# A change to a kernel

A Trainium2 kernel in raw Bass. Each change is traced through the code before it is run; then its result is given, and at the end why.

## The inputs

From the reference program:

~~~python
D_MODEL = 1024
BATCH = 1
SEQ = 1024
DEPTH = 1
D_MIX = D_MODEL
A_HEADS = 8
A_HEAD_DIM = 64
D_A = A_HEADS * A_HEAD_DIM
B_GROUPS = 8
B_GROUP_DIM = 64
D_B = B_GROUPS * B_GROUP_DIM
D_IN = 2 * D_A + D_B
CHUNK = 128
N_EXPERTS = 64
TOP_K = 8
N_EXPERT_GROUPS = 8
TOPK_GROUPS = 4
D_EXPERT = 256
D_SHARED = 256
ROUTED_SCALE = 2.5
EXPERT_BLOCK = 128
EPS = 1e-6
kernel_name = "hybrid_sgu_fnet_moe_encoder"
_drawn_inputs = setup_inputs
def setup_inputs(seed: int = 0) -> dict:
    key = jax.random.key(seed)
    ks = jax.random.split(key, 22)
    f32 = jnp.float32
    L = DEPTH
    def nrm(k, shape, scale):
        return jax.random.normal(k, shape, f32) * scale
    return {
        "x": jax.random.normal(ks[0], (BATCH, SEQ, D_MODEL), f32),
        "norm1_g": 1.0 + nrm(ks[1], (L, D_MODEL), 0.01),
        "w_in": nrm(ks[2], (L, D_MODEL, D_IN), D_MODEL ** -0.5),
        "sgu_ln_g": 1.0 + nrm(ks[3], (L, D_A), 0.01),
        "sgu_ln_b": nrm(ks[4], (L, D_A), 0.02),
        "w_spatial": nrm(ks[5], (L, A_HEADS, CHUNK, CHUNK), CHUNK ** -0.5),
        "b_spatial": 1.0 + nrm(ks[6], (L, A_HEADS, CHUNK), 0.01),
        "out_norm_a_g": 1.0 + nrm(ks[7], (L, D_A), 0.01),
        "out_norm_b_g": 1.0 + nrm(ks[8], (L, D_B), 0.01),
        "w_out": nrm(ks[9], (L, D_MIX, D_MODEL), D_MIX ** -0.5),
        "norm2_g": 1.0 + nrm(ks[10], (L, D_MODEL), 0.01),
        "w_router": nrm(ks[11], (L, D_MODEL, N_EXPERTS), D_MODEL ** -0.5),
        "router_bias": nrm(ks[12], (L, N_EXPERTS), 0.01),
        "w_gate": nrm(ks[13], (L, N_EXPERTS, D_MODEL, D_EXPERT), D_MODEL ** -0.5),
        "w_up": nrm(ks[14], (L, N_EXPERTS, D_MODEL, D_EXPERT), D_MODEL ** -0.5),
        "w_down": nrm(ks[15], (L, N_EXPERTS, D_EXPERT, D_MODEL), D_EXPERT ** -0.5),
        "ws_gate": nrm(ks[16], (L, D_MODEL, D_SHARED), D_MODEL ** -0.5),
        "ws_up": nrm(ks[17], (L, D_MODEL, D_SHARED), D_MODEL ** -0.5),
        "ws_down": nrm(ks[18], (L, D_SHARED, D_MODEL), D_SHARED ** -0.5),
        "final_norm_g": 1.0 + nrm(ks[19], (D_MODEL,), 0.01),
    }
def setup_inputs(seed=0):
    import zlib
    import numpy as np
    out = dict(_drawn_inputs(seed))
    spreads = {}
    factors = {}
    for name, (base, spread) in spreads.items():
        noise = np.random.default_rng([zlib.crc32(name.encode()), seed]).standard_normal(out[name].shape)
        drawn = base * np.exp(spread * noise) if base else spread * noise
        out[name] = __import__('jax').numpy.asarray(drawn.astype(out[name].dtype))
    for name, factor in factors.items():
        out[name] = (out[name] * factor).astype(out[name].dtype)
    return out
~~~

## The kernel

This version passes the check below. Parts that the changes do not touch are left out, as marked.

~~~python
from contextlib import ExitStack
import concourse.bass as bass
from concourse import mybir
P = 128
D = 1024
S = 1024
NC = S // P
KD = D // P
DA = 512
NH = 8
HD = DA // NH
NE = 64
# ... lines 13 to 16 left out
F = 256
KF = F // P
# ... lines 19 to 21 left out
NITEM = (S * TOPK) // P + NE
TAB = NITEM + 8
# ... lines 24 to 27 left out
TURN = 3
GU_PARTS = 4
ALU = mybir.AluOpType
ACT = mybir.ActivationFunctionType
AX = mybir.AxisListType
# ... lines 33 to 36 left out
I32 = mybir.dt.int32
U32 = mybir.dt.uint32
R8 = 0.5 ** 0.5
def build(nc, x, g1, w_in, ln_g, ln_b, wsT, bsT, ga, gb, w_out, g2, w_router, rbias, wg, wu, wd,
          sg, su, sd, dft_pos, dft_ch, gf, out, hn_d, y_d):
    ctx = ExitStack()
    with ctx:
        top = [nc.sbuf_base]
        def place(name, shape, dt, at=None):
            size = 2 if dt in (BF16, F16) else 4
            n = size
            for s in shape[1:]:
                n *= s
            n = (n + 31) // 32 * 32
            if at is None:
                at = top[0]
                top[0] += n
            return nc.alloc_sbuf_tensor_at(name, shape, dt, offset=at)
        base0 = top[0] = (top[0] + 63) // 64 * 64
        KB = 1024
# ... lines 57 to 64 left out
        R_AT = D_AT + 8 * KB
# ... lines 66 to 89 left out
        hsT = place("hsT", [P, KF, S], F32, S_AT)
        dpos = place("dpos", [P, 2, 8, P], F32, D_AT)
        sd_w = place("sd_w", [P, KF, D], F32, D_AT)
# ... lines 93 to 99 left out
        mark = place("mark", [P, 2, TOPK, TAB], F16, R_AT + 6 * KB + 256)
        count_row = place("count_row", [P, TAB], F16, R_AT + 10 * KB + 768)
        copy_row = place("copy_row", [P, TAB], F32, R_AT + 11 * KB + 320)
        token = place("token", [P, NC], F32, R_AT + 11 * KB + 896)
        raw_gu = place("raw_gu", [P, 2, 2, KD, F], F32, U_AT)
        raw_dn = place("raw_dn", [P, 2, KF, D], F32, Z_AT)
        w_gu = place("w_gu", [P, 2, 2, 2, KD, F], F32R, X_AT)
        w_dn = place("w_dn", [P, 2, 2, KF, D], F32R, W_AT)
        s_tmp = place("s_tmp", [P, 2, 512], F32, W_AT + 24 * KB)
        Xg = place("Xg", [P, TURN, GATED], F32, W_AT + 32 * KB)
        xTh = place("xTh", [P, KD, P], F32R, R_AT)
        ob = place("ob", [P, TURN, D], F32, S_AT)
        xTl = place("xTl", [P, KD, P], F32R, R_AT + 4 * KB)
        g2_row = place("g2_row", [P, D], F32)
        idx_all = place("idx_all", [P, TAB], I32, top[0] - 4 * KB)
        row_all = place("row_all", [P, TAB], I32, top[0] - 3 * KB)
        le = place("le", [P, 4, NE], F32, top[0] - 2 * KB)
# ... lines 117 to 122 left out
        hTh = place("hTh", [P, KF, P], F32R, C_AT + 2 * KB)
        wsp = place("wsp", [P, NH, P], F32)
        M_AT = top[0] - 4 * KB
        rt_b = place("rt_b", [P, NC, NE], F32, M_AT + KB)
        slot8 = place("slot8", [P, NC, TOPK], F32, M_AT)
        item_i = place("item_i", [P, NC, TOPK], I32, M_AT + 256)
        item8 = place("item8", [P, NC, TOPK], F32, M_AT + 512)
        place8 = place("place8", [P, NC, TOPK], F32, M_AT + 768)
        m8 = place("m8", [P, 2, NG, 8], F32, M_AT)
        geq = place("geq", [P, 2, NG, TOPG], F32, M_AT + 512)
# ... lines 133 to 138 stand in the diff
        bsp = place("bsp", [P, NH], F32)
        ident = place("ident", [P, P], F32)
        wr_sb = place("wr_sb", [P, KD, NE], F32)
        hTl = place("hTl", [P, KF, P], F32R, top[0] - 2 * KB)
        rb_row = place("rb_row", [P, NE], F32)
        tri = place("tri", [P, P], BF16)
        triI = place("triI", [NE, NE], BF16)
        ones = place("ones", [P, P], BF16)
# ... lines 147 to 151 left out
        gidxf = place("gidxf", [P, NC, TOPG], F32)
        gi = place("gi", [P, NG], F32)
        gm = place("gm", [P, NC, NG], F32)
        gsum = place("gsum", [P, NC], F32)
        grec = place("grec", [P, NC], F32)
        pidx = place("pidx", [P, 1], F32)
        dump = place("dump", [P, 1], F32)
# ... lines 159 to 165 stand in the diff
        gate = place("gate", [P, TURN], F32)
        zero = place("zero", [P, P], F32)
        idxg = place("idxg", [P, TURN], I32)
        idxs = place("idxs", [P, TURN], I32)
        assert top[0] <= nc.sbuf_usable_end, (top[0], nc.sbuf_usable_end)
        gf_row = place("gf_row", [P, D], F32, R_AT + 8 * KB)
        ya_in = place("ya_in", [P, NC, D], F32, U_AT)
        yb_in = [place("yb_in0", [P, NC // 2, D], F32, Z_AT), place("yb_in1", [P, NC // 2, D], F32, T_AT)]
        yc_in = place("yc_in", [P, NC, D], F32, X_AT)
        ps = [ctx.enter_context(nc.psum_tensor(f"ps{i}", [P, 512], F32)) for i in range(6)]
        ps_out = ctx.enter_context(nc.psum_tensor("ps_out", [P, 1024], F32))
        ps += [ps_out[:, 0:512], ps_out[:, 512:1024]]
        def sem(name):
            return ctx.enter_context(nc.semaphore(name))
        s_x = [sem(f"rows_in{c}") for c in range(NC)]
        s_wi = [sem(f"w_in_uv_in{k}") for k in range(KD)]
        s_g1, s_wib, s_small, s_dft = sem("g1_in"), sem("w_in_b_in"), sem("small_in"), sem("dft_in")
        s_wo_in, s_sh_in, s_sd_in, s_gf = sem("w_out_in"), sem("shared_in"), sem("shared_down_in"), sem("gf_in")
        s_lr, s_eps = sem("v_rstd"), sem("eps_added")
        s_cst, s_mk, s_info = sem("consts_ready"), sem("const_made"), sem("table_rows")
        s_sq, s_r1, s_xs, s_t1, s_t1a, s_t1d = (sem(n) for n in (
            "sq1", "rstd1", "xn_rows", "xn_tr", "xn_evac_act", "xn_evac_dve"))
        s_za, s_ge, s_ln, s_vp, s_zb, s_ze = (sem(n) for n in (
            "za_done", "gelu_done", "ln_step", "v_ready", "zb_done", "zT_ready"))
        s_wih, s_wil, s_xth, s_xtl = (sem(n) for n in ("w_in_high", "w_in_rest", "xT_high", "xT_rest"))
        s_sg, s_ya, s_sqa, s_ra, s_yn, s_ta, s_tae = (sem(n) for n in (
            "sgu_done", "ya_ready", "sqa", "rstda", "ya_normed", "ya_tr", "ya_evac"))
        s_bf, s_v, s_va, s_vd, s_y, s_sqb, s_rb, s_yb, s_tb, s_tbe = (sem(n) for n in (
            "butterfly", "V_done", "V_evac_act", "V_evac_dve", "Y_done", "sqb", "rstdb", "yb_ready", "yb_tr",
            "yb_evac"))
        s_wo, s_hx, s_sq2, s_r2, s_hn, s_t3, s_t3a, s_t3d, s_rt, s_sc = (sem(n) for n in (
            "w_out_done", "h_ready", "sq2", "rstd2", "hn_rows", "hn_tr", "hn_evac_act", "hn_evac_dve", "router_done",
            "scores_ready"))
        s_woh, s_wol, s_ch, s_cl = (sem(n) for n in ("w_out_high", "w_out_rest", "cat_high", "cat_rest"))
        s_hst = [sem(f"hn_stored{i}") for i in range(2)]
        s_q, s_ssi, s_hm, s_sdn, s_y0, s_dz = (sem(n) for n in (
# ... lines 202 to 207 stand in the diff
        s_pick, s_table, s_idx, s_gt, s_gi = (sem(n) for n in (
            "pick_ready", "table_chunk_done", "index_tables", "gate_kept", "gather_column"))
        s_ga = [sem(f"rows_gathered{u}") for u in range(TURN)]
        s_tr, s_xa, s_xd, s_gu, s_si, s_h, s_ht, s_he = (sem(n) for n in (
            "x_tr", "xT_act", "xT_dve", "gate_up", "silu", "h_rows", "h_tr", "hT_ready"))
        s_dn, s_oa, s_turn = sem("down_done"), sem("out_act"), sem("pool_turn")
        s_add = [sem(f"rows_added{u}") for u in range(TURN)]
        s_gu_in = [sem(f"gate_up_in{i}") for i in range(2)]
        s_dn_in = [sem(f"down_in{i}") for i in range(2)]
        s_rg, s_rd, s_turn_sp = sem("gate_up_landed"), sem("down_landed"), sem("sp_turn")
        s_hg, s_lg, s_hd, s_ld, s_hl = (sem(n) for n in ("gu_high", "gu_rest", "down_high", "down_rest", "hT_rest"))
        s_yl = [sem(f"y_last_in{c}") for c in range(NC)]
        s_both, s_sum = sem("copies_summed"), sem("last_copy_summed")
        s_sqf, s_rf, s_of, s_ost = sem("sqf"), sem("rstdf"), sem("out_rows"), sem("out_stored")
# ... lines 222 to 230 left out
        spread = lambda ap, n: ap.rearrange("(a n) -> a n", a=1).to_broadcast([P, n])
        def load_gu(eng, e, at):
            eng.dma_start(raw_gu[:, at, 0, :, :], wg[e].rearrange("(p k) f -> p k f", k=KD)).then_inc(s_gu_in[at], 16)
            eng.dma_start(raw_gu[:, at, 1, :, :], wu[e].rearrange("(p k) f -> p k f", k=KD)).then_inc(s_gu_in[at], 16)
        def load_dn(eng, e, at):
            eng.dma_start(raw_dn[:, at, :, :], wd[e].rearrange("(k p) d -> p k d", p=P)).then_inc(s_dn_in[at], 16)
        def gu_part(t, at, m):
            v = t[:, bass.ds(at, 1), m // 2, (m % 2) * 4:(m % 2) * 4 + 4, :]
            return v.rearrange("p a k f -> p (a k) f")
        def turns(eng):
            return eng.value_load(ends[0:1, 0:1], min_val=NE // TURN, max_val=(NITEM + 1) // TURN)
        def last_turn(eng):
            return eng.value_load(ends[0:1, 1:2], min_val=NE // TURN - 1, max_val=(NITEM + 1) // TURN - 1)
        def last_item(eng):
            return eng.value_load(ends[0:1, 2:3], min_val=NE - 1, max_val=NITEM)
        def look(eng, row, i, top_val):
            return eng.value_load(tab[row:row + 1, bass.ds(i, 1)], min_val=0, max_val=top_val)
# ... lines 248 to 251 left out
        def _(sp):
# ... lines 253 to 272 left out
            sp.dma_start(dump_flat, zero[:, None, :].to_broadcast([P, KD, P])).then_inc(s_dz, 16)
            sp.dma_start(y23_flat, zero[:, None, :].to_broadcast([P, 2 * (ROWS // P) * KD, P])).then_inc(s_zst, 16)
# ... lines 275 to 280 left out
            sp.dma_start(w_out_sb[:, :, :], w_out.rearrange("(k p) d -> p k d", p=P)).then_inc(s_wo_in, 16)
            sp.wait_ge(s_v, 8)
            sp.dma_start(sgu_w[:, 0, :, :], sg.rearrange("(p k) f -> p k f", k=KD)).then_inc(s_sh_in, 16)
            sp.dma_start(sgu_w[:, 1, :, :], su.rearrange("(p k) f -> p k f", k=KD)).then_inc(s_sh_in, 16)
            sp.wait_ge(s_y, 8)
            sp.dma_start(sd_w[:, :, :], sd.rearrange("(k p) d -> p k d", p=P)).then_inc(s_sd_in, 16)
            for c in range(NC):
# ... lines 288 to 312 stand in the diff
            def dn_landed(at, fills):
                sp.wait_ge(s_dn_in[at], fills * 16)
                sp.sem_inc(s_rd, 1)
            gu_landed(0, 1)
            dn_landed(1, 1)
            def store_y0(c):
# ... lines 319 to 322 left out
            load_next_gu(2, 1)
# ... lines 324 to 327 left out
            with sp.Fori(1, NE // 2 - 1) as t:
                load_next_gu(t * 2 + 1, 0)
                gu_landed(1, t + 1)
                load_next_dn(t * 2, 1)
                dn_landed(0, t)
                load_next_gu(t * 2 + 2, 1)
                gu_landed(0, t + 1)
                load_next_dn(t * 2 + 1, 0)
                dn_landed(1, t + 1)
            load_next_gu(NE - 1, 0)
            gu_landed(1, NE // 2)
            load_next_dn(NE - 2, 1)
            dn_landed(0, NE // 2 - 1)
            gu_landed(0, NE // 2)
            load_next_dn(NE - 1, 0)
            dn_landed(1, NE // 2)
            dn_landed(0, NE // 2)
            sp.wait_ge(s_hg, NE * GU_PARTS)
            sp.sem_inc(s_turn_sp, 1)
            sp.wait_ge(s_lg, NE * GU_PARTS)
            sp.sem_inc(s_turn_sp, 1)
            sp.wait_ge(s_hd, NE * KF)
            sp.sem_inc(s_turn_sp, 1)
            sp.wait_ge(s_ld, NE * KF)
            sp.sem_inc(s_turn_sp, 1)
            before_last = last_turn(sp)
            for u in range(TURN):
                sp.wait_ge(s_add[u], before_last * 16)
                sp.sem_inc(s_turn_sp, 1)
# ... lines 357 to 362 left out
            sp.sem_inc(s_turn_sp, 1)
# ... lines 364 to 366 left out
            for u in range(TURN):
                sp.wait_ge(s_add[u], n * 16)
                sp.sem_inc(s_turn_sp, 1)
# ... lines 370 to 376 left out
        def _(pe):
            def turn_rows(src, banks, count=KD):
                for k in range(count):
                    last = pe.transpose(ps[banks[k // 4]][:, (k % 4) * P:(k % 4 + 1) * P], src[:, k:D:KD], ident[:, :])
# ... lines 381 to 477 left out
            def turn_b(s0):
# ... lines 479 to 481 left out
                for k in range(4):
                    tr = pe.transpose(ps[6 + s0 % 2][:, k * P:(k + 1) * P], yb[:, s0, k * P:(k + 1) * P], ident[:, :])
# ... lines 484 to 531 left out
            def s_gate_up(q, j):
                th, ft = q // 2, q % 2
                if q >= 2 and j == 0:
                    pe.wait_ge(s_hm, q - 1)
                for k in range(KD):
                    mm = pe.matmul(ps[2 * (q % 2) + j][:, :], sgu_w[:, j, k, ft * P:(ft + 1) * P],
                                   T[:, k, th * 512:(th + 1) * 512], start=(k == 0), stop=(k == KD - 1))
                if j == 1:
                    mm.then_inc(s_q, 1)
            def s_down(c):
                if c >= 2:
                    pe.wait_ge(s_y0, c - 1)
                for half, bank in enumerate(((0, 4), (6, 7))[c % 2]):
                    for k in range(KF):
                        mm = pe.matmul(ps[bank][:, :], hsT[:, k, c * P:(c + 1) * P],
                                       sd_w[:, k, half * 512:(half + 1) * 512], start=(k == 0), stop=(k == KF - 1))
                mm.then_inc(s_sdn, 1)
            def table(c):
                pe.wait_ge(s_pick, c + 1)
                for k in range(TOPK):
                    mm = pe.matmul(ps[5][:, 0:TAB], pick[:, c % 2, k, :], mark[:, c % 2, k, :],
                                   start=(c == 0 and k == 0), stop=(c == NC - 1 and k == TOPK - 1))
                mm.then_inc(s_table, 1)
# ... lines 555 to 558 left out
            s_gate_up(0, 0)
            pe.wait_ge(s_mask, 1)
            pe.wait_ge(s_sc, NC)
            flat = mask[:, :, :].rearrange("p c e -> p (c e)")
            pe.matmul(ps[4][:, :], tri[:, :], flat, start=True, stop=True)
            for d in range(1, NC):
                mm = pe.matmul(ps[4][:, d * NE:], ones[:, :], flat[:, 0:(NC - d) * NE], start=False, stop=True,
                               skip_group_check=True)
            for c in range(NC):
# ... lines 568 to 591 stand in the diff
            def gate_up(i, e, at):
                pe.wait_ge(s_hg, (e + 1) * GU_PARTS)
                pe.wait_ge(s_lg, (e + 1) * GU_PARTS)
                pe.wait_ge(s_xd, 2 * i + 2)
                for k in range(KD):
                    for x_, part in ((xTh, 0), (xTh, 1), (xTl, 0)):
                        mm = pe.matmul(ps[3][:, :], x_[:, k, :], w_gu[:, bass.ds(at, 1), part, :, k, :],
                                       start=(k == 0 and part == 0 and x_ is xTh), stop=(k == KD - 1 and x_ is xTl))
                mm.then_inc(s_gu, 1)
            def down(i, e, at, first=False):
                pe.wait_ge(s_hd, (e + 1) * 2)
                pe.wait_ge(s_ld, (e + 1) * 2)
# ... lines 604 to 606 left out
                for half in range(2):
                    for k in range(KF):
                        for h_, part in ((hTh, 0), (hTh, 1), (hTl, 0)):
                            mm = pe.matmul(ps[6 + half][:, :], h_[:, k, :],
                                           w_dn[:, bass.ds(at, 1), part, k, half * 512:(half + 1) * 512],
                                           start=(k == 0 and part == 0 and h_ is hTh), stop=(k == KF - 1 and h_ is hTl))
                mm.then_inc(s_dn, 1)
            def turn_h(i):
                pe.wait_ge(s_h, i + 1)
                for k in range(KF):
                    tr = pe.transpose(ps[5][:, k * P:(k + 1) * P], hh[:, k * P:(k + 1) * P], ident[:, :])
                tr.then_inc(s_ht, 1)
            def expert(i):
                e = look(pe, 0, i, NE - 1)
                return e, place_of(pe, e)
            def item(i, u, turn, now, before):
                turn_item((u + 1) % TURN, turn + 1 if u + 1 < TURN else turn + 2)
                if before:
                    down(i - 1, *before, first=isinstance(i, int) and i == 1)
                after_this = expert(i + 1)
                turn_h(i)
                gate_up(i + 1, *after_this)
                return after_this
            def turn_of_items(turn, before):
                now = expert(turn * TURN)
                for u in range(TURN):
                    now, before = item(turn * TURN + u, u, turn, now, before), now
                return before
# ... lines 635 to 644 stand in the diff
            turn_of_items(0, None)
            last = last_item(pe)
            with pe.Fori(1, turns(pe)) as t:
                turn_of_items(t, expert(t * TURN - 1))
            down(last, *expert(last))
        @block.scalar
        def _(act):
# ... lines 652 to 761 left out
            def split_gu(at, parts):
                for m in parts:
                    act.activation(gu_part(w_gu[:, :, 0, :, :, :], at, m), gu_part(raw_gu, at, m), ACT.Copy).then_inc(s_hg, 1)
            def split_dn(at):
                for k in range(KF):
                    act.activation(w_dn[:, bass.ds(at, 1), 0, k, :], raw_dn[:, bass.ds(at, 1), k, :],
                                   ACT.Copy).then_inc(s_hd, 1)
# ... lines 769 to 813 left out
            act.wait_ge(s_tab, 1)
# ... lines 815 to 830 left out
        def _(dv):
            def norm_x(c):
# ... lines 833 to 837 left out
                dv.scalar_tensor_tensor(out=rows[:, c % 2, :], in0=x_ring[:, c % 2, :], scalar=rs[:, 0, c:c + 1],
                                        in1=g1_row[:, :], op0=ALU.mult, op1=ALU.mult).then_inc(s_xs, 1)
# ... lines 840 to 843 left out
            def norm_v(c):
# ... lines 845 to 849 left out
                dv.tensor_scalar(v_sb[:, c, :], v_sb[:, c, :], bag[:, c, 0:1], vr[:, c:c + 1], ALU.subtract,
                                 ALU.mult).then_inc(s_ln, 1)
            def rest_x(c):
# ... lines 853 to 855 left out
                dv.tensor_tensor(xt_rest[:, c % 2, :, :], T[:, :, c * P:(c + 1) * P],
                                 xt_high[:, c % 2, :, :].bitcast(F32), ALU.subtract).then_inc(s_xtl, 1)
            norm_x(0)
            norm_x(1)
            for c in range(NC):
                evac_x(c)
                rest_x(c)
                if c == 0:
                    for k in range(KD):
                        dv.wait_ge(s_wih, k + 1)
                        dv.tensor_tensor(w_in_rest[:, k, 0:2 * DA], w_in_sb[:, k, 0:2 * DA],
                                         w_in_high[:, k, :].bitcast(F32), ALU.subtract).then_inc(s_wil, 1)
# ... lines 868 to 873 left out
            for h in range(NH):
                dv.wait_ge(s_sg, h + 1)
                heads = u_sb[:, :, h * HD:(h + 1) * HD]
                dv.scalar_tensor_tensor(out=heads, in0=ps[(0, 1, 6, 7)[h % 4]][:, :].rearrange(
                    "p (c d) -> p c d", c=NC), scalar=bsp[:, h:h + 1], in1=heads, op0=ALU.add,
                    op1=ALU.mult).then_inc(s_ya, 1)
            for c in range(NC):
                dv.wait_ge(s_ra, c + 1)
                dv.scalar_tensor_tensor(out=u_sb[:, c, :], in0=u_sb[:, c, :], scalar=rs[:, 1, c:c + 1],
                                        in1=ga_row[:, :], op0=ALU.mult, op1=ALU.mult).then_inc(s_yn, 1)
# ... lines 884 to 892 left out
            for et in range(4):
                dv.wait_ge(s_ze, 5 + et)
                near, far = zT[:, et, 0:512], zT[:, et, 512:1024]
                fly(dv.tensor_tensor(a[:, et, :], near, far, ALU.add),
                    dv.tensor_tensor(b[:, et, :], near, far, ALU.subtract))
                fly(dv.tensor_tensor(dif[:, et, :], b[:, et, 128:256], b[:, et, 384:512], ALU.subtract),
                    dv.tensor_tensor(tot[:, et, :], b[:, et, 128:256], b[:, et, 384:512], ALU.add))
            fly(dv.tensor_tensor(U[:, 4:6, :, :], pair4(a[:, :, 0:256]), pair4(a[:, :, 256:512]), ALU.subtract),
                dv.tensor_tensor(U[:, 6:8, :, :], pair4(a[:, :, 0:256]), pair4(a[:, :, 256:512]), ALU.add))
            fly(dv.tensor_tensor(U[:, 0, :, :], U[:, 6, :, :], U[:, 7, :, :], ALU.add),
                dv.tensor_tensor(U[:, 1, :, :], U[:, 6, :, :], U[:, 7, :, :], ALU.subtract))
            fly(*(dv.scalar_tensor_tensor(out=U[:, j + im, :, :], in0=part, scalar=r, in1=b[:, :, 256 * im:256 * im + 128],
                                          op0=ALU.mult, op1=ALU.add)
                  for j, r in ((2, R8), (6, -R8)) for im, part in ((0, dif), (1, tot))))
            assert steps[0] == BUTTERFLY
            for s0 in range(NC + 1):
# ... lines 909 to 914 left out
                if s0 >= 1:
                    dv.wait_ge(s_rb, s0)
                    dv.scalar_tensor_tensor(out=yb[:, s0 - 1, :], in0=ps[(s0 - 1) % 2][:, :],
                                            scalar=rs[:, 2, s0 - 1:s0], in1=gb_row[:, :], op0=ALU.mult,
                                            op1=ALU.mult).then_inc(s_yb, 1)
                    k = s0 - 1
                    dv.wait_ge(s_woh, k + 1)
                    dv.tensor_tensor(w_out_rest[:, k, :], w_out_sb[:, k, :], w_out_high[k // 4][:, k % 4, :].bitcast(F32),
                                     ALU.subtract).then_inc(s_wol, 1)
            def rest_cat(c):
# ... lines 925 to 927 left out
                dv.tensor_tensor(cat_rest[:, c % 2, :, :], T[:, :, c * P:(c + 1) * P],
                                 cat_high[:, c % 2, :, :].bitcast(F32), ALU.subtract).then_inc(s_cl, 1)
            count = [0]
            def step(ins):
                count[0] += 1
                ins.then_inc(s_rv, 1)
                dv.wait_ge(s_rv, count[0])
            def many(instructions):
                for ins in instructions:
                    count[0] += 1
                    ins.then_inc(s_rv, 1)
                dv.wait_ge(s_rv, count[0])
            def shared_h(q):
                dv.wait_ge(s_ssi, q + 1)
                dv.tensor_tensor(hsT[:, q % 2, (q // 2) * 512:(q // 2 + 1) * 512], s_tmp[:, q % 2, :],
                                 ps[2 * (q % 2) + 1][:, :], ALU.mult).then_inc(s_hm, 1)
            def rest_gu(at, e, parts):
                for m in parts:
                    dv.wait_ge(s_hg, e * GU_PARTS + m + 1)
                    dv.tensor_tensor(gu_part(w_gu[:, :, 1, :, :, :], at, m), gu_part(raw_gu, at, m),
                                     gu_part(w_gu[:, :, 0, :, :, :], at, m).bitcast(F32), ALU.subtract).then_inc(s_lg, 1)
            def rest_dn(at, e):
                for k in range(KF):
                    dv.wait_ge(s_hd, e * KF + k + 1)
                    dv.tensor_tensor(w_dn[:, bass.ds(at, 1), 1, k, :], raw_dn[:, bass.ds(at, 1), k, :],
                                     w_dn[:, bass.ds(at, 1), 0, k, :].bitcast(F32), ALU.subtract).then_inc(s_ld, 1)
            wide = [P, NC, NE]
            def route(c):
                dv.wait_ge(s_sc, c + 1)
                r = c % 2
                step(dv.tensor_tensor(rt_a[:, c, :], scores[:, c, :], rb_row[:, :], ALU.add))
                many(dv.max(m8[:, r, g, :], rt_a[:, c, g * GE:(g + 1) * GE]) for g in range(NG))
                step(dv.tensor_tensor(gs[:, c, :], m8[:, r, :, 0], m8[:, r, :, 1], ALU.add))
# ... lines 961 to 963 left out
                step(dv.tensor_tensor(geq[:, r, :, :], gidxf[:, c:c + 1, :].to_broadcast([P, NG, TOPG]),
                                      gi[:, :, None].to_broadcast([P, NG, TOPG]), ALU.is_equal))
                step(dv.tensor_reduce(gm[:, c, :], geq[:, r, :, :], AX.X, ALU.max))
                step(dv.tensor_scalar(gs[:, c, :], gm[:, c, :], 1.0, BIG, ALU.subtract, ALU.mult))
                by_group = lambda t: t[:, c, :].rearrange("p (g e) -> p g e", g=NG)
                step(dv.tensor_tensor(by_group(rt_b), by_group(rt_a), gs[:, c, :, None].to_broadcast([P, NG, GE]),
                                      ALU.add))
# ... lines 971 to 976 left out
            for c in range(NC + 1):
                if c < NC:
                    dv.wait_ge(s_wo, c + 1)
                    dv.wait_ge(s_x[c], 32)
                    for half in range(2):
                        piece = xh[:, c, half * 512:(half + 1) * 512]
                        dv.tensor_tensor(piece, ps[2 * (c % 2) + half][:, :], piece, ALU.add).then_inc(s_hx, 1)
# ... lines 984 to 989 left out
                if c < NC:
# ... lines 991 to 994 left out
                    dv.scalar_tensor_tensor(out=rows[:, c % 2, :], in0=xh[:, c, :], scalar=rs[:, 3, c:c + 1],
                                            in1=g2_row[:, :], op0=ALU.mult, op1=ALU.mult).then_inc(s_hn, 1)
                if 2 <= c:
                    route(c - 2)
            route(NC - 1)
            dv.sem_inc(s_mask, 1)
            step(dv.tensor_tensor(rt_a[:, :, :], scores[:, :, :], mask[:, :, :], ALU.mult))
            step(dv.tensor_reduce(gsum[:, :], rt_a[:, :, :], AX.X, ALU.add))
            step(dv.reciprocal(grec[:, :], gsum[:, :]))
# ... lines 1004 to 1038 stand in the diff
            many(dv.max(slot8[:, c, :], rt_b[:, c, :]) for c in range(NC))
            step(dv.tensor_scalar(item_i[:, :, :], slot8[:, :, :], 1.0 / P, 0.5 + 0.5 / P, ALU.mult, ALU.subtract))
# ... lines 1041 to 1052 stand in the diff
                marks = [dv.tensor_scalar(mark[:, c % 2, k, :], count_row[:, :], item8[:, c, k:k + 1], token[:, c:c + 1],
                                          ALU.is_equal, ALU.mult) for k in range(TOPK)]
                picks = [dv.tensor_scalar(pick[:, c % 2, k, :], count_row[:, 1:P + 1], place8[:, c, k:k + 1], None,
                                          ALU.is_equal) for k in range(TOPK)]
                many(marks + picks)
                dv.sem_inc(s_pick, 1)
            slot_marks(0)
            slot_marks(1)
            shared_h(1)
            for c in range(2, NC):
                slot_marks(c)
                if c == 5:
# ... lines 1065 to 1075 stand in the diff
                after(dv, s_ht, i)
                dv.scalar_tensor_tensor(out=hh[:, :], in0=hs[:, :], scalar=gate[:, u:u + 1],
                                        in1=ps[3][:, F:2 * F], op0=ALU.mult, op1=ALU.mult).then_inc(s_h, 1)
            def rest_xT(i):
                for half in range(2):
                    dv.wait_ge(s_xa, 2 * i + half + 1)
                    part = slice(half * 4, half * 4 + 4)
                    dv.tensor_tensor(xTl[:, part, :], ps[1 + half][:, :].rearrange("p (k t) -> p k t", k=4),
                                     xTh[:, part, :].bitcast(F32), ALU.subtract).then_inc(s_xd, 1)
            def rest_h(i):
                dv.wait_ge(s_he, i + 1)
                dv.tensor_tensor(hTl[:, :, :], ps[5][:, 0:KF * P].rearrange("p (k t) -> p k t", k=KF),
                                 hTh[:, :, :].bitcast(F32), ALU.subtract).then_inc(s_hl, 1)
            def expert(i):
                both = look(dv, 1, i, 2 * NE - 1)
# ... lines 1091 to 1104 left out
            def turn_of_items(turn):
                coming = expert(turn * TURN + 1)
                for u in range(TURN):
                    coming = item(turn * TURN + u, u, coming)
            def y0(c):
                dv.wait_ge(s_sdn, c + 1)
                for half, bank in enumerate(((0, 4), (6, 7))[c % 2]):
                    piece = xh[:, c, half * 512:(half + 1) * 512]
                    ins = dv.tensor_tensor(piece, ps[bank][:, :], piece, ALU.add)
                ins.then_inc(s_y0, 1)
            dv.wait_ge(s_tab, 1)
            second = expert(1)
            for c in range(NC):
                y0(c)
                if c < GU_PARTS:
# ... lines 1120 to 1125 left out
            with dv.If(second[0] > 0):
                rest_gu(second[2], second[1], range(GU_PARTS))
# ... lines 1128 to 1130 left out
            def both_copies(c):
                dv.wait_ge(s_x[c], 64)
                dv.tensor_tensor(ya_in[:, c, :], ya_in[:, c, :], yb_in[c // 4][:, c % 4, :], ALU.add).then_inc(s_both, 1)
            def last_copy(c):
                dv.wait_ge(s_both, c + 1)
                dv.wait_ge(s_yl[c], 16)
                dv.tensor_tensor(ya_in[:, c, :], ya_in[:, c, :], yc_in[:, c, :], ALU.add).then_inc(s_sum, 1)
# ... lines 1138 to 1142 left out
            for c in range(NC):
# ... lines 1144 to 1146 left out
                dv.scalar_tensor_tensor(out=ya_in[:, c, :], in0=ya_in[:, c, :], scalar=rs[:, 4, c:c + 1],
                                        in1=gf_row[:, :], op0=ALU.mult, op1=ALU.mult).then_inc(s_of, 1)
        @block.gpsimd
        def _(gp):
# ... lines 1151 to 1154 left out
            make(gp.memset(ident[:, :], 0.0))
            make(gp.memset(tri[:, :], 1.0))
            make(gp.memset(triI[:, :], 1.0))
            make(gp.memset(ones[:, :], 1.0))
            make(gp.memset(nch[:, 0:1], 1.0))
            make(gp.memset(tab[:, :], 0))
# ... lines 1161 to 1163 left out
            make(gp.iota(pidx[:, :], pattern=[[1, 1]], base=0, channel_multiplier=1, allow_small_or_imprecise_dtypes=True))
            make(gp.iota(dump[:, :], pattern=[[1, 1]], base=S, channel_multiplier=1, allow_small_or_imprecise_dtypes=True))
            gp.wait_ge(s_mk, made[0])
            make(gp.affine_select(out=ident[:, :], in_=ident[:, :], compare_op=ALU.not_equal, fill=1.0, base=0,
                                  pattern=[[-1, P]], channel_multiplier=1))
            make(gp.affine_select(out=tri[:, :], in_=tri[:, :], compare_op=ALU.is_gt, fill=0.0, base=0,
                                  pattern=[[1, P]], channel_multiplier=-1))
            make(gp.affine_select(out=triI[:, :], in_=triI[:, :], compare_op=ALU.is_ge, fill=0.0, base=0,
                                  pattern=[[1, NE]], channel_multiplier=-1))
            gp.wait_ge(s_mk, made[0])
            gp.sem_inc(s_cst, 1)
            roots = [0]
            def inverse_root(dst, src, done):
                roots[0] += 1
                gp.tensor_scalar(dst, src, EPS, None, ALU.add).then_inc(s_eps, 1)
# ... lines 1179 to 1185 left out
            for step_ in range(NC + 1):
# ... lines 1187 to 1196 left out
                gp.tensor_tensor(v_sb[:, c, :], v_sb[:, c, :], lng_row[:, :], ALU.mult).then_inc(s_vp, 1)
                gp.wait_ge(s_vp, 2 * c + 1)
                gp.tensor_tensor(v_sb[:, c, :], v_sb[:, c, :], lnb_row[:, :], ALU.add).then_inc(s_vp, 1)
# ... lines 1200 to 1204 left out
            gp.iota(count_row[:, :], pattern=[[1, TAB]], base=0, channel_multiplier=0,
                    allow_small_or_imprecise_dtypes=True).then_inc(s_info, 1)
            gp.iota(copy_row[:, :], pattern=[[0, TAB // 2], [ROWS, 2]], base=0, channel_multiplier=0,
                    allow_small_or_imprecise_dtypes=True).then_inc(s_info, 1)
            gp.iota(token[:, :], pattern=[[P, NC]], base=-FAR, channel_multiplier=1,
                    allow_small_or_imprecise_dtypes=True).then_inc(s_info, 1)
            for c in range(NC):
                rstd(3, c, s_sq2, s_r2)
            top_row = gp.to_reg(S - 1)
            top_dump = gp.to_reg(3 * ROWS - 1)
            def gather(i, u):
                gp.tensor_copy(idxg[:, u:u + 1], idx_all[:, bass.ds(i, 1)]).then_inc(s_gi, 1)
                gp.wait_ge(s_gi, i + 1)
                gp.sem_inc(s_turn, 1)
                gp.indirect_dma_start(out=Xg[:, u, :], out_offset=None, in_=hn_d[:, :],
# ... lines 1220 to 1226 stand in the diff
                gp.tensor_copy(gate[:, u:u + 1], Xg[:, u, bass.ds(e + D, 1)]).then_inc(s_gt, 1)
                gp.wait_ge(s_gt, i + 1)
            def add_rows(i, u, turn, same_copy=False):
                after(gp, s_add[u], 16 * turn)
                gp.sem_inc(s_turn, 1)
                gp.tensor_copy(idxs[:, u:u + 1], row_all[:, bass.ds(i, 1)]).then_inc(s_sc_col, 1)
                gp.wait_ge(s_sc_col, i + 1)
                gp.sem_inc(s_turn, 1)
# ... lines 1235 to 1241 left out
                gp.sem_inc(s_turn, 1)
                gp.indirect_dma_start(out=y_d[:, :], out_offset=bass.IndirectOffsetOnAxis(ap=idxs[:, u:u + 1], axis=0),
                                      in_=ob[:, u, :], in_offset=None, compute_op=ALU.add,
                                      bounds_check=top_dump).then_inc(s_add[u], 16)
            def item(i, u, turn, same_copy=False):
                keep_gate(i + 1, (u + 1) % TURN)
                gather(i + 1 + TURN, (u + 1) % TURN)
                if not (isinstance(i, int) and i == 0):
                    add_rows(i - 1, (u - 1) % TURN, turn if u else turn - 1, same_copy and u > 0)
            def turn_of_items(turn, same_copy=False):
                for u in range(TURN):
                    item(turn * TURN + u, u, turn, same_copy)
# ... lines 1254 to 1256 left out
            gp.wait_ge(s_tab, 1)
# ... lines 1258 to 1260 left out
            for i in range(TURN):
                gather(i, i)
            keep_gate(0, 0)
            gather(TURN, 0)
# ... lines 1265 to 1271 left out
            two_less = gp.value_load(ends[0:1, 4:5], min_val=NE // TURN - 2, max_val=(NITEM + 1) // TURN - 2)
            turn_of_items(two_less + 1, same_copy=True)
            add_rows(last, TURN - 1, turn, same_copy=True)
# ... lines 1275 to 1316 left out
~~~

## The check

Each version is built for the chip and then run in the instruction-level simulator with its race detector on. The run must end, and the outputs must be finite and agree with the reference within bounds. A version can fail by a data race, a semaphore race, a deadlock, NaN or inf, wrong values, a read of memory that it has not written, or a refusal by the build. The simulator fills memory that was never written with NaN and refuses most reads of bytes that still belong to an earlier tile.

## Change 1, to the kernel above

~~~diff
--- before.py
+++ after.py
@@ -133,6 +133,8 @@
         gs = place("gs", [P, NC, NG], F32, M_AT + 768)
         gtop = place("gtop", [P, NC, 8], F32, M_AT + 3 * KB)
         gidx = place("gidx", [P, NC, 8], U32, M_AT + 3 * KB + 256)
+        key_t = place("key_t", [NE, 4, NE], F32, M_AT)
+        multi = place("multi", [NE, P], BF16, M_AT + 3 * KB + 768)
         late_row = place("late_row", [P, TAB], F32, M_AT + 3 * KB)
         etop = place("etop", [P, NC, 8], F32, M_AT + 3 * KB + 512)
         junk = place("junk", [P, D], BF16)
@@ -159,7 +161,11 @@
         nch = place("nch", [NE, 1 + MAXCH], F32)
         nchb = place("nchb", [NE, P], BF16)
         cols = place("cols", [P, 12], F32)
-        tab = place("tab", [2, TAB], I32)
+        tab = place("tab", [3, TAB], I32)
+        identb = place("identb", [NE, NE], BF16)
+        upto = place("upto", [NE, NE], BF16)
+        kinds = place("kinds", [NE, 4], F32)
+        pidx1 = place("pidx1", [P, 1], F32)
         ends = place("ends", [P, 8], I32)
         late = place("late", [P, 1], F32)
         mhalf = place("mhalf", [P, 1], F32)
@@ -202,6 +208,7 @@
             "shared_gu", "shared_silu", "shared_h", "shared_down", "y0_ready", "dump_zeroed"))
         s_yst = [sem("y0_stored_low"), sem("y0_stored_high")]
         s_mask, s_chunks, s_cols = sem("mask_ready"), sem("chunks_ready"), sem("item_cols_ready")
+        s_kinds = sem("kinds_ready")
         s_rv, s_pm, s_tab = sem("routing_step"), sem("routing_matmul"), sem("tables_ready")
         s_gates, s_gst, s_zst = sem("gates_ready"), sem("gates_stored"), sem("second_copy_zeroed")
         s_sc_col = sem("scatter_column")
@@ -288,25 +295,27 @@
                 sp.wait_ge(s_hn, c + 1)
                 sp.dma_start(hn_v[c, :, 0:D], rows[:, c % 2, :]).then_inc(s_hst[c % 2], 16)
             sp.wait_ge(s_wo, NC)
-            for e in range(2):
-                load_gu(sp, e, 1 - e)
-                load_dn(sp, e, 1 - e)
             sp.wait_ge(s_gates, 1)
             sp.dma_start(gates_v[:, :, D:], rt_a[:, :, :]).then_inc(s_gst, 16)
+            sp.wait_ge(s_tab, 1)
+            for j in range(2):
+                e = look(sp, 2, j, NE - 1)
+                load_gu(sp, e, 1 - j)
+                load_dn(sp, e, 1 - j)
             sp.wait_ge(s_gu_in[1], 32)
             sp.sem_inc(s_rg, 1)
-            def load_next_gu(e, at):
-                sp.wait_ge(s_hg, (e - 1) * GU_PARTS)
+            def load_next_gu(j, at):
+                sp.wait_ge(s_hg, (j - 1) * GU_PARTS)
                 sp.sem_inc(s_turn_sp, 1)
-                sp.wait_ge(s_lg, (e - 1) * GU_PARTS)
+                sp.wait_ge(s_lg, (j - 1) * GU_PARTS)
                 sp.sem_inc(s_turn_sp, 1)
-                load_gu(sp, e, at)
-            def load_next_dn(e, at):
-                sp.wait_ge(s_hd, (e - 1) * KF)
+                load_gu(sp, look(sp, 2, j, NE - 1), at)
+            def load_next_dn(j, at):
+                sp.wait_ge(s_hd, (j - 1) * KF)
                 sp.sem_inc(s_turn_sp, 1)
-                sp.wait_ge(s_ld, (e - 1) * KF)
+                sp.wait_ge(s_ld, (j - 1) * KF)
                 sp.sem_inc(s_turn_sp, 1)
-                load_dn(sp, e, at)
+                load_dn(sp, look(sp, 2, j, NE - 1), at)
             def gu_landed(at, fills):
                 sp.wait_ge(s_gu_in[at], fills * 32)
                 sp.sem_inc(s_rg, 1)
@@ -568,24 +577,29 @@
                 mm = pe.matmul(ps[5][0:NE, 0:1], mask[:, c, :], ones[:, 0:1], start=(c == 0), stop=(c == NC - 1))
             mm.then_inc(s_pm, 1)
             s_gate_up(0, 1)
+            pe.wait_ge(s_kinds, 1)
+            pe.matmul(ps[6][:, 0:NE], multi[:, :], tri[0:NE, 0:NE], start=True, stop=True)
+            pe.matmul(ps[6][:, NE:2 * NE], multi[:, :], identb[:, :], start=True, stop=True)
+            pe.matmul(ps[6][:, 2 * NE:2 * NE + 1], multi[:, :], ones[0:NE, 0:1], start=True, stop=True).then_inc(s_pm, 1)
+            s_gate_up(1, 0)
             pe.wait_ge(s_chunks, 1)
-            pe.matmul(ps[6][:, 0:NE], nchb[:, :], triI[:, :], start=True, stop=True).then_inc(s_pm, 1)
-            s_gate_up(1, 0)
+            pe.matmul(ps[7][:, 0:NE], nchb[:, :], upto[:, :], start=True, stop=True)
+            pe.matmul(ps[7][:, NE:2 * NE], nchb[:, :], identb[:, :], start=True, stop=True)
+            pe.matmul(ps[7][:, 2 * NE:3 * NE], ones[0:NE, :], upto[:, :], start=True, stop=True)
+            pe.matmul(ps[7][:, 3 * NE:3 * NE + 1], nchb[:, :], ones[0:NE, 0:1], start=True, stop=True).then_inc(s_pm, 1)
+            s_gate_up(1, 1)
             pe.wait_ge(s_cols, 1)
-            pe.matmul(ps[7][0:2, 0:P], cols[:, 0:2], ident[:, :], start=True, stop=True).then_inc(s_pm, 1)
-            s_gate_up(1, 1)
+            pe.matmul(ps[6][0:3, 0:P], cols[:, 0:3], ident[:, :], start=True, stop=True).then_inc(s_pm, 1)
             s_gate_up(2, 0)
+            s_gate_up(2, 1)
             table(0)
             table(1)
-            s_gate_up(2, 1)
+            s_gate_up(3, 0)
             table(2)
             table(3)
-            s_gate_up(3, 0)
+            s_gate_up(3, 1)
             table(4)
             table(5)
-            s_gate_up(3, 1)
-            table(6)
-            table(7)
             def turn_item(u, fills):
                 pe.wait_ge(s_ga[u], 16 * fills)
                 turn_rows(Xg[:, u, :], (1, 2)).then_inc(s_tr, 1)
@@ -635,10 +649,14 @@
             pe.wait_ge(s_sd_in, 16)
             pe.wait_ge(s_tab, 1)
             pe.wait_ge(s_hm, 4)
-            for c in range(4):
+            s_down(0)
+            s_down(1)
+            table(6)
+            table(7)
+            for c in range(2, 6):
                 s_down(c)
             turn_item(0, 1)
-            for c in range(4, NC):
+            for c in range(6, NC):
                 s_down(c)
             gate_up(0, *expert(0))
             pe.wait_ge(s_y0, NC)
@@ -1004,35 +1022,59 @@
             step(dv.tensor_scalar(grec[:, :], grec[:, :], RSCALE, None, ALU.mult))
             step(dv.tensor_tensor(rt_a[:, :, :], rt_a[:, :, :], grec[:, :, None].to_broadcast(wide), ALU.mult))
             dv.sem_inc(s_gates, 1)
+            step(dv.tensor_tensor(identb[:, :], triI[:, :], tri[0:NE, 0:NE], ALU.subtract))
+            step(dv.tensor_scalar(pidx1[:, :], pidx[:, :], 1.0, None, ALU.add))
             dv.wait_ge(s_pm, 1)
+            step(dv.tensor_scalar(multi[:, :], ps[5][0:NE, 0:1].to_broadcast([NE, P]), float(P), None, ALU.is_gt))
+            dv.sem_inc(s_kinds, 1)
             for j in range(1, MAXCH):
                 step(dv.scalar_tensor_tensor(out=nch[:, j:j + 1], in0=ps[5][0:NE, 0:1], scalar=float(P * j),
                                              in1=nch[:, j - 1:j], op0=ALU.is_gt, op1=ALU.add))
             step(dv.tensor_copy(nchb[:, :], nch[:, MAXCH - 1:MAXCH].to_broadcast([NE, P])))
-            dv.sem_inc(s_chunks, 1)
             dv.wait_ge(s_hst[0], 16 * 4)
             dv.wait_ge(s_hst[1], 16 * 4)
             dv.wait_ge(s_t3, NC)
+            dv.wait_ge(s_info, 3)
+            dv.wait_ge(s_pm, 2)
+            before, is_multi = ps[6][0:NE, 0:NE], ps[6][0:NE, NE:2 * NE]
+            n_multi, n_single = kinds[:, 0:1], kinds[:, 1:2]
+            many((dv.tensor_scalar(n_multi, ps[6][0:NE, 2 * NE:2 * NE + 1], 1.0, None, ALU.max),
+                  dv.tensor_scalar(kinds[:, 2:3], ps[6][0:NE, 2 * NE:2 * NE + 1], -1.0, float(NE), ALU.mult, ALU.add),
+                  dv.tensor_tensor(key_t[:, 0, :], count_row[0:NE, 0:NE], before, ALU.subtract)))
+            step(dv.tensor_scalar(n_single, kinds[:, 2:3], 1.0, None, ALU.max))
+            many((dv.tensor_scalar(key_t[:, 0, :], key_t[:, 0, :], 0.5, n_multi, ALU.add, ALU.mult),
+                  dv.tensor_scalar(key_t[:, 1, :], before, 0.5, n_single, ALU.add, ALU.mult)))
+            step(dv.scalar_tensor_tensor(out=key_t[:, 1, :], in0=key_t[:, 1, :], scalar=0.25, in1=key_t[:, 0, :],
+                                         op0=ALU.add, op1=ALU.subtract))
+            step(dv.tensor_tensor(key_t[:, 1, :], key_t[:, 1, :], is_multi, ALU.mult))
+            step(dv.tensor_tensor(key_t[:, 0, :], key_t[:, 0, :], key_t[:, 1, :], ALU.add))
+            step(dv.tensor_tensor(key_t[:, 2, :], key_t[:, 0, :], ident[0:NE, 0:NE], ALU.mult))
+            step(dv.tensor_reduce(kinds[:, 3:4], key_t[:, 2, :], AX.X, ALU.add))
+            step(dv.tensor_scalar(upto[:, :], key_t[:, 0, :], kinds[:, 3:4], None, ALU.is_ge))
+            dv.sem_inc(s_chunks, 1)
             shared_h(0)
-            dv.wait_ge(s_pm, 2)
-            step(dv.tensor_copy(le[:, 2, :], ps[6][:, 0:NE]))
+            dv.wait_ge(s_pm, 3)
+            step(dv.tensor_copy(le[:, 2, :], ps[7][:, 0:NE]))
             step(dv.tensor_scalar(le[:, 0, :], le[:, 2, :], pidx[:, 0:1], None, ALU.is_le))
             step(dv.tensor_tensor(le[:, 1, :], le[:, 0, :], le[:, 2, :], ALU.mult))
+            step(dv.tensor_reduce(cols[:, 8:9], le[:, 0, :], AX.X, ALU.add))
+            step(dv.scalar_tensor_tensor(out=le[:, 0, :], in0=ps[7][:, 2 * NE:3 * NE], scalar=pidx1[:, 0:1],
+                                         in1=count_row[:, 0:NE], op0=ALU.is_equal, op1=ALU.mult))
             step(dv.tensor_reduce(cols[:, 2:3], le[:, 0, :], AX.X, ALU.add))
             step(dv.tensor_reduce(cols[:, 3:4], le[:, 1, :], AX.X, ALU.max))
-            step(dv.tensor_scalar(cols[:, 0:1], cols[:, 2:3], float(NE - 1), None, ALU.min))
+            step(dv.tensor_scalar(cols[:, 0:1], cols[:, 8:9], float(NE - 1), None, ALU.min))
             step(dv.tensor_scalar(cols[:, 4:5], cols[:, 3:4], pidx[:, 0:1], None, ALU.is_equal))
-            step(dv.tensor_scalar(cols[:, 5:6], cols[:, 2:3], float(NE), None, ALU.is_lt))
+            step(dv.tensor_scalar(cols[:, 5:6], cols[:, 8:9], float(NE), None, ALU.is_lt))
             step(dv.tensor_tensor(cols[:, 6:7], cols[:, 4:5], cols[:, 5:6], ALU.mult))
             step(dv.tensor_tensor(cols[:, 7:8], cols[:, 0:1], cols[:, 0:1], ALU.add))
             step(dv.tensor_tensor(cols[:, 1:2], cols[:, 7:8], cols[:, 6:7], ALU.add))
             dv.sem_inc(s_cols, 1)
-            step(dv.tensor_scalar(ends[0:1, 0:1], ps[6][0:1, NE - 1:NE], 1.0, 1.0 / TURN, ALU.add, ALU.mult))
+            step(dv.tensor_scalar(ends[0:1, 0:1], ps[7][0:1, 3 * NE:3 * NE + 1], 1.0, 1.0 / TURN, ALU.add, ALU.mult))
             many((dv.tensor_scalar(ends[0:1, 1:2], ends[0:1, 0:1], 1.0, None, ALU.subtract),
                   dv.tensor_scalar(ends[0:1, 2:3], ends[0:1, 0:1], float(TURN), 1.0, ALU.mult, ALU.subtract),
                   dv.tensor_scalar(ends[0:1, 4:5], ends[0:1, 0:1], 2.0, None, ALU.subtract)))
-            many((dv.memset(le[:, 3, 0:1], 0.0),
-                  dv.tensor_scalar(le[:, 3, 1:NE], le[:, 2, 0:NE - 1], float(P), None, ALU.mult)))
+            step(dv.tensor_tensor(le[:, 3, :], le[:, 2, :], ps[7][:, NE:2 * NE], ALU.subtract))
+            step(dv.tensor_scalar(le[:, 3, :], le[:, 3, :], float(P), None, ALU.mult))
             step(dv.scalar_tensor_tensor(out=rt_b[:, :, :], in0=ps[4][:, :].rearrange("p (c e) -> p c e", c=NC),
                                          scalar=1.0, in1=le[:, 3:4, :].to_broadcast(wide), op0=ALU.add, op1=ALU.add))
             step(dv.tensor_tensor(rt_b[:, :, :], rt_b[:, :, :], mask[:, :, :], ALU.mult))
@@ -1041,12 +1083,11 @@
             step(dv.tensor_copy(item8[:, :, :], item_i[:, :, :]))
             step(dv.scalar_tensor_tensor(out=place8[:, :, :], in0=item8[:, :, :], scalar=-float(P), in1=slot8[:, :, :],
                                          op0=ALU.mult, op1=ALU.add))
-            many((dv.tensor_scalar(ends[:, 3:4], le[:, 2, NE - 1:NE], 1.0, 1.0 / TURN, ALU.add, ALU.mult),))
+            many((dv.tensor_scalar(ends[:, 3:4], ps[7][:, 3 * NE:3 * NE + 1], 1.0, 1.0 / TURN, ALU.add, ALU.mult),))
             step(dv.tensor_copy(late[:, :], ends[:, 3:4]))
             step(dv.tensor_scalar(late[:, :], late[:, :], 1.0, float(TURN), ALU.subtract, ALU.mult))
-            dv.wait_ge(s_pm, 3)
-            dv.tensor_copy(tab[0:2, 0:P], ps[7][0:2, 0:P]).then_inc(s_tab, 1)
-            dv.wait_ge(s_info, 3)
+            dv.wait_ge(s_pm, 4)
+            dv.tensor_copy(tab[0:3, 0:P], ps[6][0:3, 0:P]).then_inc(s_tab, 1)
             def slot_marks(c):
                 if c >= 2:
                     dv.wait_ge(s_table, c - 1)
@@ -1065,11 +1106,11 @@
                     shared_h(2)
             step(dv.tensor_scalar(late_row[:, :], count_row[:, :], late[:, 0:1], 2.0 * ROWS, ALU.is_ge, ALU.mult))
             step(dv.tensor_tensor(copy_row[:, :], copy_row[:, :], late_row[:, :], ALU.max))
+            shared_h(3)
             dv.wait_ge(s_table, NC)
             dv.tensor_scalar(idx_all[:, :], ps[5][:, 0:TAB], float(FAR), dump[:, 0:1], ALU.add, ALU.min).then_inc(s_idx, 1)
             dv.wait_ge(s_idx, 1)
             dv.tensor_tensor(row_all[:, :], idx_all[:, :], copy_row[:, :], ALU.add).then_inc(s_idx, 1)
-            shared_h(3)
             def gated_h(i, u):
                 dv.wait_ge(s_si, i + 1)
                 dv.wait_ge(s_gt, i + 1)
@@ -1220,7 +1261,7 @@
                                       in_offset=bass.IndirectOffsetOnAxis(ap=idxg[:, u:u + 1], axis=0),
                                       bounds_check=top_row, oob_is_err=False).then_inc(s_ga[u], 16)
             def keep_gate(i, u):
-                e = look(gp, 0, i, NE - 1)
+                e = look(gp, 2, look(gp, 0, i, NE - 1), NE - 1)
                 gp.wait_ge(s_tr, i + 1)
                 after(gp, s_h, i - 2)
                 gp.sem_inc(s_turn, 1)
~~~

### Trace

1. Hunks in order.
- `key_t` is placed at M_AT and `multi` at M_AT+3K+768.
- `tab` grows to 3 rows; `identb`, `upto`, `kinds`, `pidx1` are new.
- `s_kinds` is new.
- SP loads experts after `s_tab`, taking the expert number from `tab` row 2.
- PE: three matmuls into ps[6] give s_pm=2, four into ps[7] give s_pm=3, and the cols matmul into ps[6] gives s_pm=4. The shared gate/up calls and tables shift.
- PE: `s_down(0)` and `s_down(1)` come before `table(6)` and `table(7)`; `turn_item(0, 1)` follows `s_down(5)`.
- DVE: keys, ranks, cols and ends are recomputed; `s_info` is waited earlier; `shared_h(3)` moves before the `s_table` wait.
- Pool: `keep_gate` does a double lookup.

2. Overlays. `key_t` takes 4*64*4 = 1024 B, so M_AT..M_AT+1K. It covers m8, geq, gs, slot8, item_i, item8 and place8. The router tensors are DVE's, finished through `step` waits. `slot8` and the others are written after the key steps, also waited. `rt_b` starts at M_AT+1K, so it is clear. `multi` takes 256 B at 3K+768, up to 4K. `etop` takes 8*8*4 = 256 B from 3K+512 and ends at 3K+768. `late_row` has TAB = 64+64+8 = 136, so 544 B, and ends at 3K+544. No printed tensor meets `multi`. The new plain placements add about 320 B per partition; the total cannot be formed.

3. Is the new order right? `tri` keeps col > p, so `multi`ᵀ·`tri` gives in `before[e]` the number of large experts below e. `triI - tri` is the identity, so `is_multi[e]` is correct. Single keys are (e-before+0.5)*n_multi, multiples of 0.5; large keys are (before+0.5)*n_single+0.25. They never tie, and quarters of this size are exact in fp32. The ident product and row sum give key[k]; `upto[k,e] = key[e] >= key[k]`. `ones`ᵀ·`upto` is then the inclusive rank, 1..64. With no large expert, `max(...,1.0)` keeps the keys distinct.

4. Tables. ps[7][:,0:NE] is the sum of chunks of the experts up to e, its end item. The count of ends ≤ p is the position of item p, in cols 8, clamped into cols 0. Cols 2 sums e where rank = p+1: the expert at position p for p<64, zero beyond. The start test uses `le[:,1]`, computed before `le[:,0]` is overwritten. `le[:,3]` = (end - nch)*128 is each expert's first slot, replacing the shifted prefix that index order allowed. The total chunk count comes from column 3*NE, used in both `ends` writes.

5. Consumers of position against expert. PE, with `look(pe, 0, ...)`, waits `(e + 1) * GU_PARTS`: a position, matching the load sequence. SP loads `wg[e]` with row 2 at j. Trips: j=0 into slot 1, j=1 into slot 0; t=1 loads 3 then 4; the tail loads 63. The thresholds `(j - 1) * GU_PARTS` are the old ones. `keep_gate` needs the real gate column and gets it by row 2 of row 0. All three rows are written by one copy, `tab[0:3, 0:P]`, which increments `s_tab`; Pool and SP wait `s_tab` first. Columns 128..135 keep the memset zero.

6. PSUM banks. Several `start=True, stop=True` matmuls share ps[6] or ps[7]. The Trainium skill's PSUM page says the first-matmul flag clears bits over the bank and leaves the data; each group is one matmul on its own columns, so nothing is lost. PE refills ps[7] after `s_chunks`, which follows DVE's last read of the first ps[6] results. The cols matmul overwrites ps[6] after `s_cols`, when DVE is reading ps[7] and ps[4], not ps[6]. `s_down(1)` takes ps[6] and ps[7] after `s_tab`, whose increment rides on the last ps[6] read; ps[7] reads are `step`-waited earlier. `s_down(0)` takes ps[4]; the `rt_b` read of ps[4] precedes `s_tab`. ps[5] counts are read before any `s_pick`.

7. Operands. No VectorE instruction takes two PSUM tensors: `count_row - before`, `le - ps[7]` and `key_t * is_multi` each have one. All start at partition 0. Float16 `count_row` enters through the read converter. `count_row` is now read early, but `dv.wait_ge(s_info, 3)` moved ahead of it. `tri`, `triI` and `ident` come from Pool before `s_cst`; the `s_t3` and `s_pm` counts DVE depends on come after PE's use of `ident`.

8. Does PE see complete data? `s_kinds` follows `step` on `multi` and `identb`; `s_chunks` follows `step` on `nchb` and `upto`; `s_cols` follows `step` on cols 0..2. Each `sem_inc` stands behind a completion wait. One `then_inc` on the last matmul of a group suffices, since the Trainium skill states matmuls complete in program order.

9. Deadlock round routing: `s_chunks` needs s_pm=2, which needs only `s_kinds`. `shared_h(0)` needs gate/up 0, issued before the `s_kinds` wait. `s_gate_up(2, 0)` needs s_hm=1. `table(0)` and `table(1)` need slot_marks 0 and 1; `s_gate_up(3, 0)` needs s_hm=2, right after those. `shared_h(2)` at c==5 follows slot_marks(5), which waits s_table≥4, i.e. table(3), placed earlier on PE. `table(5)` needs s_pick=6. slot_marks(7) waits s_table≥6, met by table(5).

10. Tail: PE's `wait_ge(s_hm, 4)` now precedes table(6) and table(7). `shared_h(3)` precedes `dv.wait_ge(s_table, NC)`, so that cycle is cut. Then s_table=8, `idx_all`, y0(0), and s_down(2) with s_y0≥1.

11. Later `turn_item(0, 1)`: s_down(5) needs s_y0≥4, so y0(0..3) must not depend on gathered rows. The printed guard `if c < GU_PARTS` covers c=0..3; its body is left out. A weight split there would be fed by SP after `s_tab`, already reached.

12. Later weight loads: could something before `s_tab` wait on them? The printed DVE and PE lines before `s_tab` wait on no weight semaphore. ScalarE's order of shared silu 0 against its first `split_gu` is left out; only silu 0 matters, as `shared_h(1)` stands after `s_tab`. Moving the loads later only widens the reuse of the U and Z areas.

13. Weighing: no printed line yields a race, stale read or wrong rank. The riskiest new access is PE's overwrite of ps[6] by the cols matmul, closed by `pe.wait_ge(s_cols, 1)`; the riskiest order is closed by `shared_h(3)` moving up. Residual risk lies in the unprinted ScalarE and y0 lines and the space total. The forecast is a pass.

Verdict before the run: it passes the check (chance of passing: 82 in 100).

### Result

The version passed the check. It also gave the right result on a Trainium2 chip.

## Why change 1 passed

A near version deadlocked:

~~~text
DeadlockException: Deadlock detected!
simulate(): machine quiescent with 45 timeline(s) still parked — deadlock:
  core 0 I-2148: parked on SemWait { wait: SyncWait { sync_type: semaphore, id: 180, ant_name: Some("shared_h"), wait_mode: sem_ge_imm, wait_value: Some(4), wait_reg: None }, receive_overhead_ns: 29 }
  core 0 I-278: parked on SemWait { wait: SyncWait { sync_type: semaphore, id: 182, ant_name: Some("y0_ready"), wait_mode: sem_ge_imm, wait_value: Some(1), wait_reg: None }, receive_overhead_ns: 0 }
[cut]
~~~

From that version to this one:

~~~diff
--- before.py
+++ after.py
@@ -1107,9 +1107,9 @@
             step(dv.tensor_scalar(late_row[:, :], count_row[:, :], late[:, 0:1], 2.0 * ROWS, ALU.is_ge, ALU.mult))
             step(dv.tensor_tensor(copy_row[:, :], copy_row[:, :], late_row[:, :], ALU.max))
+            shared_h(3)
             dv.wait_ge(s_table, NC)
             dv.tensor_scalar(idx_all[:, :], ps[5][:, 0:TAB], float(FAR), dump[:, 0:1], ALU.add, ALU.min).then_inc(s_idx, 1)
             dv.wait_ge(s_idx, 1)
             dv.tensor_tensor(row_all[:, :], idx_all[:, :], copy_row[:, :], ALU.add).then_inc(s_idx, 1)
-            shared_h(3)
             def gated_h(i, u):
                 dv.wait_ge(s_si, i + 1)
~~~

PE now runs `pe.wait_ge(s_hm, 4)`, then `s_down(0)` and `s_down(1)`, and only then `table(6)` and `table(7)`. On DVE, `dv.wait_ge(s_table, NC)` asks for all 8 tables, and the fourth `s_hm` increment comes from `shared_h(3)`. In this version `shared_h(3)` stands before that wait. Its own input, the silu of gate/up 3, follows `s_gate_up(3, 1)`, which PE issues earlier. So `s_hm` reaches 4, PE passes, and `s_table` reaches 8.

The near version kept `shared_h(3)` after `dv.wait_ge(s_table, NC)`. PE then needs `s_hm` 4 before `table(6)`, while DVE needs `table(7)` before giving the fourth `s_hm`. The message names `shared_h` with wait value 4, likely PE's wait. The timeline parked on `y0_ready` at 1 is likely a follower, since `y0` comes after the blocked part of DVE. DVE's park on `s_table` is not in the printed part of the message.

In the kernel before the change both tables preceded `pe.wait_ge(s_hm, 4)`, so the late `shared_h(3)` was safe there. The deciding rule comes from the code: each queue stops at its wait, and the two waits may not each depend on an increment behind the other.

The trace in hindsight. Step 10 decided it: it saw that `pe.wait_ge(s_hm, 4)` now comes before `table(6)` and `table(7)`, and that moving `shared_h(3)` ahead of the `s_table` wait cuts the cycle; the near run, which lacks only that move, stuck at `shared_h` 4 as that cycle predicts. Step 2 has one false sentence, that no printed tensor meets `multi`: `wsp` takes 4 KiB and `M_AT` is `top[0] - 4 * KB` right after it, so `key_t` and `multi` both lie inside `wsp`, as `rt_b` already did; the pass shows no race from that reuse. Steps 11 and 12 rested on left-out lines: the body under `if c < GU_PARTS` and ScalarE's order of the first silu against `split_gu`. The pass settles both for deadlock in the simulator, and also the space total that step 2 could not form. The right result on the chip is reported separately.

To carry over. When work on one engine is moved behind a semaphore wait, check that the engine supplying that semaphore does not first wait for the moved work; here the tables moved behind `s_hm` 4, so `shared_h(3)` had to move ahead of the wait for all tables.
